# Two modulated transformer layers with sigmoid and differential softmax attention

A Trainium2 kernel in raw Bass, and a series of changes to it. Each change is traced through the code, then its result is given.

The kernel runs two layers over 512 prompt tokens and eight samples of 16 new tokens each, with attention of the samples over cached keys and values. Each engine has its own program, and counted semaphores, several of them started at `HEAD`, order every hand-over between engines and DMA queues. TensorE projects with weights and activations split into a high and a low part, eight PSUM banks hold the results, and VectorE and ScalarE read them out. In the second layer's prompt attention, TensorE's scores pass to VectorE's `maxes`, ScalarE's `exps`, VectorE's `combine`, and back to TensorE's `turn_b` and `values_b`, four units for each of eight pairs. The sample attention then runs with two buffers per cache, and its output rows go through `o_scratch` in DRAM back into `obuf`.

## The inputs

The reference program's inputs, by name, type and shape:

~~~text
x_prompt: float32 [1, 512, 1024]
x_sample: float32 [8, 16, 1024]
c_prompt: float32 [1, 1024]
c_sample: float32 [8, 1024]
cache_a_k: float32 [1, 8, 256, 16, 64]
cache_a_v: float32 [1, 8, 256, 16, 64]
cache_b_k: float32 [8, 256, 8, 2, 64]
cache_b_v: float32 [8, 256, 8, 128]
ln_pre_a: float32 [1, 1024]
ln_post_a: float32 [1, 1024]
mod_w_a: float32 [1, 1024, 3072]
mod_b_a: float32 [1, 3072]
w_in_a: float32 [1, 1024, 4096]
w_out_a: float32 [1, 1024, 1024]
ln_kv: float32 [1024]
mod_w_kv: float32 [1024, 2048]
mod_b_kv: float32 [2048]
w_kv_b: float32 [1024, 2048]
ln_pre_b: float32 [1, 1024]
ln_post_b: float32 [1, 1024]
mod_w_b: float32 [1, 1024, 3072]
mod_b_b: float32 [1, 3072]
w_in_b: float32 [1, 1024, 2048]
w_out_b: float32 [1, 1024, 1024]
lambda_q1: float32 [1, 64]
lambda_k1: float32 [1, 64]
lambda_q2: float32 [1, 64]
lambda_k2: float32 [1, 64]
subln_b: float32 [1, 128]
~~~

## The kernel

This version passes the check below. Parts that the changes do not touch are left out, as marked.

~~~python
import math
from contextlib import ExitStack
import numpy as np
import concourse.bass as bass
from concourse import mybir
from concourse.alu_op_type import AluOpType as ALU
F32 = mybir.dt.float32
BF16 = mybir.dt.bfloat16
F32R = mybir.dt.float32r
ACT = mybir.ActivationFunctionType
AX = mybir.AxisListType
P = 128
D = 1024
KT = D // P
SEQ = 512
NT = SEQ // P
NSEQ = 8
NEW = 16
TT = NT + 1
TOK = TT * P
PAST = 256
PK = PAST // P
KEYS = PAST + NEW
PAIRS = 8
HD = 64
NC = 512
ROWS = 1 + NSEQ
SCALE = HD ** -0.5
EPS = 1e-6
NEG = -1e30
ROT = HD // 4
HALF = ROT // 2
LAMBDA_INIT = 0.8 - 0.6 * math.exp(-0.3)
HEAD = 8
UNITS = [(h, i) for i in (3, 2, 1, 0) for h in (0, 1)]
KB = 256
C_ID, C_SEL, C_EXP, C_EXS, C_COS, C_SIN, C_M0, C_M1 = 0, 128, 137, 265, 393, 433, 473, 474
C_PAIR = 475
C_N = C_PAIR + 2 * P
# ... lines 40 to 60 left out
def mask_table():
    q, k = np.arange(P)[:, None], np.arange(P)[None, :]
    return np.concatenate([
        np.where(k < q, 0.0, NEG), np.where(k // HD <= q // HD, 0.0, NEG),
        np.where(np.arange(NEW)[None, :] < q % NEW, 0.0, NEG), np.eye(P)], axis=1).astype(np.float32)
def build(nc, i, o):
    ctx = ExitStack()
    with ctx:
        def sb(name, shape, dt=F32):
            return ctx.enter_context(nc.sbuf_tensor(name, shape, dt))
        def sem(name):
            return ctx.enter_context(nc.semaphore(name))
        arena = sb("arena", [P, 141 * KB])
        at = [0]
        def region(kb):
            a = arena[:, at[0] * KB:(at[0] + kb) * KB]
            at[0] += kb
            return a
        X, RA, RB, RC, RD, KN = (region(20) for _ in range(6))
        WR, RH = region(16), region(5)
        def tok(r):
            return r.rearrange("p (t n) -> p t n", t=TT)
        def feat(r):
            return r.rearrange("p (k n) -> p k n", k=KT)
        def sub(r, a, n):
            return r[:, int(a * KB):int(a * KB) + n]
        def cut(r, a, /, **dims):
            names = " ".join(dims)
            return sub(r, a, math.prod(dims.values())).rearrange(f"p ({names}) -> p {names}", **dims)
# ... lines 90 to 95 left out
        G = [sb(f"gate_{l}", [P, 2, D]) for l in "ab"]
# ... lines 97 to 117 left out
        def msum(pos):
            return sub(RH, 3, NC) if pos % 2 == 0 else sub(RC, 16, NC) if pos < 4 else sub(X, 16, NC)
# ... lines 120 to 126 left out
        AT = cut(KN, 0, h=2, j=NT, q=NC)
# ... lines 128 to 142 left out
        WTW = P + NEW
# ... lines 144 to 147 left out
        ps = [ctx.enter_context(nc.psum_tensor(f"bank{b}", [P, NC], F32)) for b in range(8)]
# ... lines 149 to 171 left out
        def piece(w, c, s):
            return w.rearrange("(k p) n -> p k n", p=P)[:, 2 * s:2 * s + 2, NC * c:NC * (c + 1)]
# ... lines 174 to 179 left out
        SL = 4
# ... lines 181 to 194 left out
        for pos, m in enumerate(order):
            tasks += [(pos, r) for r in range(1 if mods[m][2] < 4 else 2)]
            task_end.append(len(tasks))
        def tasks_of(ci):
            return [n for n, (pos, _) in enumerate(tasks) if 0 <= ci < 6 and pos in (4 + 2 * ci, 5 + 2 * ci)]
        s_const, s_mask, s_x, s_c, s_vec = sem("const_in"), sem("mask_in"), sem("x_in"), sem("c_in"), sem("vectors_in")
# ... lines 201 to 236 left out
        def wait_slot_used(eng, n):
            ci, s = divmod(n, SL)
            if s == SL - 1:
                eng.wait_ge(s_pj, TT * (ci + 1))
            else:
                eng.wait_ge(s_wu, (SL - 1) * ci + s + 1)
        def wait_read(eng, ci, t):
            for e, v_ in freed[ci, t]:
                eng.wait_ge({"act": s_pjA, "dve": s_pjV}[e], v_)
        def wait_chunk_read(eng, ci):
            for t in (TT - 2, TT - 1):
                wait_read(eng, ci, t)
        STAGES = ("xa", "ka", "qa", "xb", "kb", "qb", "og")
        GROUPS = [("s", 0), ("s", 1)] + [("p", k) for k in range(KT)]
# ... lines 251 to 259 left out
        def tr_done(n, e):
            return sum(e in u for u in uses[:n + 1])
        def wait_tr_read(eng, n):
            for e in uses[n]:
                eng.wait_ge({"act": s_trA, "dve": s_trV}[e], tr_done(n, e))
        def wait_stage_read(eng, st):
            n = tr_of[st][-1][0]
            for e, s_ in (("act", s_trA), ("dve", s_trV)):
                if tr_done(n, e):
                    eng.wait_ge(s_, tr_done(n, e))
        def tr_dst(dst, g):
            kind, k = GROUPS[g]
            return dst[:, k, 0:SEQ] if kind == "p" else dst[:, 4 * k:4 * k + 4, SEQ:TOK]
        def tr_bank(n, g):
            b = ps[n % 4]
            return b[:, :] if GROUPS[g][0] == "p" else b[:, :].rearrange("p (a n) -> p a n", a=4)
        H_BASE = {"xa": 0, "ya": KT, "kv": 2 * KT, "b": 3 * KT, "yb": 4 * KT}
# ... lines 277 to 291 left out
        def _(sp):
            sp.dma_start(cin, i["cT"]).then_inc(s_c, 16)
            sp.dma_start(const[:, :], i["consts"]).then_inc(s_const, 16)
            sp.dma_start(first[0], i["mod_w_a"][0].rearrange("(k p) n -> p k n", p=P)[:, :, 0:NC]).then_inc(s_first[0], 16)
            sp.dma_start(x[:, 0:NT, :], i["x_prompt"].rearrange("b (t p) n -> p (b t) n", p=P)).then_inc(s_x, 16)
            sp.dma_start(x[:, NT, :], i["x_sample"].rearrange("s q n -> (s q) n")).then_inc(s_x, 16)
# ... lines 298 to 305 left out
            def load(n):
                ci, s = divmod(n, SL)
                if n >= 2:
                    sp.wait_ge(s_wlo, n - 1)
                sp.dma_start(wraw[n % 2].rearrange("p (k n) -> p k n", k=2), piece(chunks[ci][1], chunks[ci][2], s))\
                    .then_inc(s_w[n % 2], 16)
# ... lines 312 to 317 left out
            sp.wait_ge(s_maskb, 1)
            for n in range(SL * YA):
                ci, s = divmod(n, SL)
                if n >= 1:
                    sp.wait_ge(s_mu, n)
                for b in range(2):
                    m = order[4 + 2 * ci + b]
                    sp.dma_start(mraw[b], piece(mods[m][1], mods[m][2], s)).then_inc(s_mw[b], 16)
                if 2 <= n + 2 < SL * YA:
                    load(n + 2)
            def gates(l, slots):
                def one(p, b):
                    sp.dma_start(wraw[b].rearrange("p (k n) -> p k n", k=KT), gcols[l][:, :, bass.ts(p, P)]).then_inc(s_gw[l][b], 16)
                sp.wait_ge(s_wlo, slots)
                one(0, 0)
                one(1, 1)
                with sp.Fori(0, PAIRS // 2 - 1) as it:
                    for b in range(2):
                        sp.wait_ge(s_glo[l], it * 2 + (HEAD + b + 1))
                        one(it * 2 + (b + 2), b)
            gates(0, SL * YA)
            sp.wait_ge(s_glo[0], HEAD + PAIRS)
            load(SL * YA)
            load(SL * YA + 1)
            sp.wait_ge(a_or, HEAD + PAIRS)
            sp.wait_ge(s_stored["ak"], 32)
            sp.wait_ge(s_stored["av"], 32)
            with sp.Fori(0, NSEQ // 2) as it:
                for b in range(2):
                    s = it * 2 + b
                    sp.wait_ge(c_kt, s * 4 + (HEAD - 4))
                    sp.dma_start(kc[b], caches["ak"][s]).then_inc(c_k[b], 16)
                    sp.wait_ge(c_av, s * 2 + (HEAD - 2))
                    sp.dma_start(vc[b], caches["av"][s]).then_inc(c_v[b], 16)
                    sp.dma_start(vnew[b][0:NEW, :], av_rows[s]).then_inc(c_vn[b], 16)
            sp.wait_ge(c_z, HEAD + 2 * NSEQ)
            sp.dma_start(x[:, 0:NT, :], i["x_prompt"].rearrange("b (t p) n -> p (b t) n", p=P)).then_inc(s_xr, 16)
            sp.dma_start(x[:, NT, :], i["x_sample"].rearrange("s q n -> (s q) n")).then_inc(s_xr, 16)
            for n in range(SL * YA + 2, SL * B0 + 2):
                load(n)
            for t in range(TT):
                sp.wait_ge(s_x2, t + 1)
                sp.dma_start(x_scratch[:, t, :], x[:, t, :]).then_inc(s_xs, 16)
            for n in range(SL * B0 + 2, SL * YB):
                load(n)
            gates(1, SL * YB)
            sp.wait_ge(s_glo[1], HEAD + PAIRS)
            load(SL * YB)
            load(SL * YB + 1)
            sp.wait_ge(b_or, HEAD + NT * PAIRS)
            sp.wait_ge(s_stored["bv"], 32)
            with sp.Fori(0, NSEQ // 2) as it:
                for b in range(2):
                    s = it * 2 + b
                    sp.wait_ge(d_kt, s * 4 + (HEAD - 4))
                    sp.dma_start(kcb[b], caches["bk"][s]).then_inc(d_k[b], 16)
                    sp.wait_ge(d_o, s + (HEAD - 1))
                    for k in range(PK):
                        sp.dma_start(vcb[b][:, k], caches["bv"][s, :, k].rearrange("p (c n) -> p c n", c=2)).then_inc(d_v[b], 16)
                    sp.dma_start(vnewb[b][0:NEW], bv_rows[s].rearrange("q (c n) -> q c n", c=2)).then_inc(d_vn[b], 16)
            for b in range(2):
                sp.wait_ge(d_out[b], HEAD + 16 * 4 * NSEQ // 2)
            sp.dma_start(obuf[:, NT, :].rearrange("p (g j n) -> p g j n", g=2, j=4),
                         o_scratch.rearrange("s q g j n -> (s q) g j n")).then_inc(s_oin, 16)
            sp.wait_ge(s_tr, tr_of["og"][-1][0] + 1)
            sp.dma_start(x[:, :, :], x_scratch).then_inc(s_xr, 16)
            for n in range(SL * YB + 2, SL * len(chunks)):
                load(n)
            for t in range(TT):
                sp.wait_ge(s_x2, TT + t + 1)
                sp.dma_start(out_p["y"][:, t, :] if t < NT else out_s["y"], x[:, t, :]).then_inc(s_out, 16)
            sp.wait_ge(s_out, 16 * TT)
            sp.wait_ge(s_stored["bk"], 32)
        @block.gpsimd
        def _(pool):
            for s in (a_qz, a_vst, c_q, b_qz, d_q):
                pool.sem_inc(s, HEAD)
            zeros = [0]
            def zero(a):
                zeros[0] += 1
                nc.gpsimd.memset(a, 0.0).then_inc(s_zero, 1)
                pool.wait_ge(s_zero, zeros[0])
            def store(name, src, ci):
                wait_chunk_read(pool, ci)
                pool.dma_start(out_p[name], src[:, 0:NT, :]).then_inc(s_stored[name], 16)
                pool.dma_start(out_s[name], src[:, NT, :]).then_inc(s_stored[name], 16)
# ... lines 404 to 423 left out
            for b in range(2):
                zero(qz[HD:P, b, 0, :])
                zero(qz[0:HD, b, 1, :])
            with pool.Fori(0, PAIRS // 2) as it:
                for b in range(2):
                    p = it * 2 + b
# ... lines 430 to 434 left out
            zero(qb)
            with pool.Fori(0, NSEQ // 2) as it:
                for b in range(2):
                    stage_new(it * 2 + b, b, kT, qT, ktc, qb, c_q, c_z)
            pool.wait_ge(s_rot, 1)
            store("bk", kbn, 9)
            store("bv", vb, 11)
            wait_chunk_read(pool, 13)
            wait_stage_read(pool, "qb")
            pool.wait_ge(s_stored["bk"], 32)
            for b in range(2):
                zero(qz[HD:P, b, 0, :])
# ... lines 447 to 457 left out
        def _(act):
# ... lines 459 to 480 left out
            def h_high(name, k):
                split_ready(act, name, k)
                nc.scalar.activation(hhi[:, k, :], h_src[name][:, k, :], ACT.Copy).then_inc(s_hhi, 1)
# ... lines 484 to 506 left out
            def read_transposes(stage, dst):
                for g, (n, es) in enumerate(tr_of[stage]):
                    if "act" in es:
                        act.wait_ge(s_tr, n + 1)
                        nc.scalar.activation(tr_dst(dst, g), tr_bank(n, g), ACT.Copy).then_inc(s_trA, 1)
            def affine(dst, k, bank, vs):
                nc.scalar.activation(dst, bank, ACT.Identity, bias=modT[:, vs, k, 0:1], scale=modT[:, vs + 1, k, 0:1])\
                    .then_inc(s_trA, 1)
# ... lines 515 to 528 left out
            def g_high(l, p, b):
                act.wait_ge(s_gw[l][b], (p - b) * 8 + 16)
                act.wait_ge(s_g[l], p * 2 + (HEAD - 2))
                nc.scalar.activation(whl[:, b, 0, :], wraw[b], ACT.Copy).then_inc(s_ghi[l], 1)
            def read_g(l, p, half):
                act.wait_ge(s_g[l], p * 2 + (HEAD + half + 1))
                nc.scalar.activation(gT[:, p, 320 * half:320 * (half + 1)], ps[7][:, 0:320], ACT.Copy).then_inc(s_gr[l], 1)
# ... lines 536 to 544 left out
            def read_at(p, u):
# ... lines 546 to 549 left out
                nc.scalar.activation(AT[:, h, 0:q + 1, P * q:P * (q + 1)],
                                     ps[4 + u % 2][:, 0:P * (q + 1)].rearrange("p (j n) -> p j n", j=q + 1),
                                     ACT.Copy).then_inc(a_at, 1)
            def pair_a(p, b, more):
                for u in range(4):
                    sig(p, u + 4)
# ... lines 556 to 572 left out
            def read_k(ktcs, ready, done, s, b):
                for c in (0, 2):
                    act.wait_ge(ready, s * 4 + (HEAD + c + 1))
                    nc.scalar.activation(ktcs[b][:, 2 * c:2 * c + 2, 0:PAST],
                                         ps[0][:, :].rearrange("p (a n) -> p a n", a=2), ACT.Copy).then_inc(done, 1)
            def sig_s(s):
                for g in range(2):
                    act.wait_ge(c_z, s * 2 + (HEAD + g + 1))
                    act.wait_ge(c_t, s * 2 + (HEAD + g - 1))
                    nc.scalar.activation(sbeta[:, g, :], ps[2 + g][:, 0:KEYS], ACT.Sigmoid, scale=SCALE)
                    nc.scalar.activation(sstay[:, g, :], ps[2 + g][:, 0:KEYS], ACT.Sigmoid, scale=-SCALE).then_inc(c_sig, 1)
            def sample_a(s, b, more):
                if more:
                    read_k(ktc, c_kt, c_krA, s + 1, 1 - b)
# ... lines 587 to 609 left out
            def y_root(layer):
                act.wait_ge(s_yv, layer + 1)
                nc.scalar.activation(yvar[:, 2, :], yvar[:, 1, :], ACT.Sqrt).then_inc(s_ysr, 1)
# ... lines 613 to 624 left out
            read_transposes("qb", qbT)
            act.wait_ge(s_stored["bk"], 32)
            wait_stage_read(act, "qb")
            def exps(p, u):
# ... lines 629 to 635 left out
            def read_wt(p, u):
                w = P * (NT - u)
                act.wait_ge(b_t, p * NT + (HEAD + u + 1))
                act.wait_ge(b_o, p * NT + (HEAD + u - 1))
                nc.scalar.activation(wT[:, u % 2, 0:w], ps[4 + u % 2][:, 0:w], ACT.Copy).then_inc(b_wt, 1)
            def read_o(p, u):
                act.wait_ge(b_o, p * NT + (HEAD + u + 1))
                nc.scalar.activation(obuf[:, NT - 1 - u, bass.ts(p, P)], ps[6][:, 0:P], ACT.Copy,
                                     scale=small[:, 34 + 4 * u:35 + 4 * u]).then_inc(b_or, 1)
            def pair_b(p, b, more):
                for u in range(NT):
                    if u < NT - 1:
                        exps(p, u + 1)
                    elif more:
                        exps(p + 1, 0)
                    read_wt(p, u)
                    if u:
                        read_o(p, u - 1)
                    if u == 0 and more:
                        g_high(1, p + 1, 1 - b)
                    if u == 1:
                        read_g(1, p, 0)
                read_o(p, NT - 1)
                read_g(1, p, 1)
            g_high(1, 0, 0)
            exps(0, 0)
            with act.Fori(0, PAIRS // 2 - 1) as it:
                for b in range(2):
                    pair_b(it * 2 + b, b, True)
            pair_b(PAIRS - 2, 0, True)
            pair_b(PAIRS - 1, 1, False)
            def exps_s(s):
                for g in range(2):
                    act.wait_ge(d_nb, s * 2 + (HEAD + g + 1))
                    act.wait_ge(d_wt, s + HEAD)
                    nc.scalar.activation(spr[:, g, :], ps[2 + g][:, 0:KEYS], ACT.Exp, bias=small[:, 18 + g:19 + g],
                                         scale=SCALE, accum_out=small[:, 20 + g:21 + g]).then_inc(d_p, 1)
            def sample_b(s, b, more):
                if more:
                    read_k(ktcb, d_kt, d_krA, s + 1, 1 - b)
                act.wait_ge(d_wt, s + (HEAD + 1))
                act.wait_ge(d_o, s + HEAD)
                nc.scalar.activation(swT[:, 0:2, 0:P], ps[4][:, 0:2 * P].rearrange("p (k n) -> p k n", k=2), ACT.Copy)
                nc.scalar.activation(swT[0:NEW, 2, 0:P], ps[4][0:NEW, 2 * P:3 * P], ACT.Copy).then_inc(d_wtr, 1)
                if more:
                    exps_s(s + 1)
                act.wait_ge(d_o, s + (HEAD + 1))
                act.wait_ge(d_out[b], (s - b) * 32 + HEAD)
                nc.scalar.activation(osb[:, b], ps[5][:, 0:2 * P], ACT.Copy).then_inc(d_or, 1)
                act.wait_ge(d_or, s + (HEAD + 1))
                for j in range(4):
                    act.dma_start(o_scratch[s][:, :, j, :],
                                  osb[32 * j:32 * j + NEW, b].rearrange("p (g n) -> p g n", g=2)).then_inc(d_out[b], 16)
            act.wait_ge(b_or, HEAD + NT * PAIRS)
            act.wait_ge(b_w, HEAD + NT * PAIRS)
            read_k(ktcb, d_kt, d_krA, 0, 0)
            exps_s(0)
            with act.Fori(0, NSEQ // 2 - 1) as it:
                for b in range(2):
                    sample_b(it * 2 + b, b, True)
            sample_b(NSEQ - 2, 0, True)
            sample_b(NSEQ - 1, 1, False)
            act.wait_ge(s_gr[1], HEAD + 2 * PAIRS)
            w_high(SL * YB)
            for b in range(2):
                act.wait_ge(d_out[b], HEAD + 16 * 4 * NSEQ // 2)
            act.wait_ge(d_wt, HEAD + NSEQ)
            for t in range(TT):
                if t == NT:
                    act.wait_ge(s_oin, 16)
                if t >= 2:
                    act.wait_ge(s_oss, t - 1)
                nc.scalar.activation(sq[:, t % 2, :], obuf[:, t, :], ACT.Square).then_inc(s_osq, 1)
            act.wait_ge(s_ov, 1)
# ... lines 710 to 717 left out
        def _(dve):
            chain = [0]
            def link(ins):
                chain[0] += 1
                ins.then_inc(s_dve, 1)
                dve.wait_ge(s_dve, chain[0])
# ... lines 724 to 774 left out
            def h_low(name, k):
                dve.wait_ge(s_hhi, H_BASE[name] + k + 1)
                nc.vector.tensor_tensor(hlo[:, k, :], h_src[name][:, k, :], hhi[:, k, :].bitcast(F32), ALU.subtract)\
                    .then_inc(s_hlo, 1)
            def read(ci):
                kind, c = chunks[ci][0], chunks[ci][2]
                for t in range(TT):
                    for e, v_ in freed[ci, t]:
# ... lines 783 to 790 left out
                        if kind[0] == "y":
                            gate = G[int(ci >= YB)][:, int(t == NT), NC * c:NC * (c + 1)]
                            nc.vector.tensor_tensor(dst, ps[t][:, :], gate, ALU.mult).then_inc(s_pjV, 1)
                        else:
                            nc.vector.tensor_copy(dst, ps[t][:, :]).then_inc(s_pjV, 1)
# ... lines 796 to 841 left out
            def prompt_affine(dst, n, g, vs):
                k = GROUPS[g][1]
                return nc.vector.tensor_scalar(dst[:, k, 0:SEQ], tr_bank(n, g), modT[:, vs + 1, k, 0:1],
                                               modT[:, vs, k, 0:1], ALU.mult, ALU.add)
# ... lines 846 to 852 left out
            def read_transposes(stage, dst):
                for g, (n, es) in enumerate(tr_of[stage]):
                    if "dve" in es:
                        dve.wait_ge(s_tr, n + 1)
                        nc.vector.tensor_copy(tr_dst(dst, g), tr_bank(n, g)).then_inc(s_trV, 1)
# ... lines 858 to 875 left out
            dve.wait_ge(s_stored["ak"], 32)
            def g_low(l, p, b):
                dve.wait_ge(s_ghi[l], p + (HEAD + 1))
                nc.vector.tensor_tensor(whl[:, b, 1, :], wraw[b], whl[:, b, 0, :].bitcast(F32), ALU.subtract)\
                    .then_inc(s_glo[l], 1)
# ... lines 881 to 887 left out
            def mul(p, u):
                w = P * (UNITS[u][1] + 1)
                dve.wait_ge(a_ex, p * 8 + (HEAD + u + 1))
                b = beta[:, u % 4, 0:w - 1]
                nc.vector.tensor_tensor(b, b, ex[:, u % 2, 0:w - 1], ALU.mult).then_inc(a_mul, 1)
            def pair_a(p, b, more):
                mul(p, 3)
                for u in range(4):
# ... lines 896 to 916 left out
            def read_k(ktcs, ready, done, s, b):
                for c in (1, 3):
                    dve.wait_ge(ready, s * 4 + (HEAD + c + 1))
                    nc.vector.tensor_copy(ktcs[b][:, 2 * c:2 * c + 2, 0:PAST],
                                          ps[1][:, :].rearrange("p (a n) -> p a n", a=2)).then_inc(done, 1)
            def diag(bank, rows, off):
                a = bank[rows, 0:NC].rearrange("p (a n) -> p a n", a=4)[:, :, off:off + NEW]
                ap = [list(x_) for x_ in a.ap]
                ap[-2][0] = P + 32
                return bass.AP(a.tensor, a.offset, ap)
            def scans_s(s):
# ... lines 928 to 933 left out
                for g in range(2):
                    dve.wait_ge(c_ex, s * 2 + (HEAD + g + 1))
                    bt = sbeta[:, g, 0:KEYS - 1]
                    nc.vector.tensor_tensor(bt, bt, sex[:, g, 0:KEYS - 1], ALU.mult).then_inc(c_mul, 1)
            def sample_a(s, b, more):
                if more:
                    read_k(ktc, c_kt, c_krV, s + 1, 1 - b)
# ... lines 941 to 953 left out
            sample_a(NSEQ - 2, 0, True)
            sample_a(NSEQ - 1, 1, False)
            w_low(SL * YA)
            dve.wait_ge(c_or, HEAD + 2 * NSEQ)
            for k in range(KT):
# ... lines 959 to 962 left out
            h_low("ya", KT - 1)
            stream(YA, B0)
            def residual(layer):
                dve.wait_ge(s_pjA, freed[(YA, YB)[layer] + 1, TT - 1][0][1])
                link(nc.vector.tensor_tensor(yvar[:, 0, :], ysq[:, 0, :], ysq[:, 1, :], ALU.add))
                nc.vector.tensor_scalar(yvar[:, 1, :], yvar[:, 0, :], 1.0 / D, EPS, ALU.mult, ALU.add).then_inc(s_yv, 1)
                dve.wait_ge(s_ysr, layer + 1)
                link(nc.vector.reciprocal(yvar[:, 0, :], yvar[:, 2, :]))
                dve.wait_ge(s_xr, 32 + 16 * layer)
                dve.wait_ge(s_pjV, freed[(YA, YB)[layer] + 1, TT - 1][1][1])
                for t in range(TT):
                    nc.vector.scalar_tensor_tensor(x[:, t, :], ysb[:, t, :], yvar[:, 0, t:t + 1], x[:, t, :],
# ... lines 975 to 993 left out
            read_transposes("qb", qbT)
            dve.wait_ge(s_stored["bk"], 32)
            def maxes(p, u):
                w = P * (NT - u)
                mx, nb = small[:, 12:14], small[:, 16 + 4 * u:18 + 4 * u]
                dve.wait_ge(b_s, p * NT + (HEAD + u + 1))
                dve.wait_ge(b_nb, p * NT + (HEAD + u))
                for c in range(2):
                    ins = nc.vector.tensor_reduce(small[:, 12 + c:13 + c], ps[2 * (u % 2) + c][:, 0:w], AX.X, ALU.max)
                ins.then_inc(b_mx, 1)
                dve.wait_ge(b_mx, p * NT + (HEAD + u + 1))
                nc.vector.tensor_scalar(nb, mx, -SCALE, None, ALU.mult).then_inc(b_nb, 1)
            def combine(p, u):
                w = P * (NT - u)
                l, r, c1 = 32 + 4 * u, 34 + 4 * u, 48 + u
                dve.wait_ge(b_p, p * (2 * NT) + (HEAD + 2 * u + 2))
                dve.wait_ge(b_or, p * NT + (HEAD + u + 1 - NT))
                nc.vector.reciprocal(small[:, r:r + 2], small[:, l:l + 2]).then_inc(b_rc, 1)
                dve.wait_ge(b_rc, p * NT + (HEAD + u + 1))
                nc.vector.scalar_tensor_tensor(small[:, c1:c1 + 1], small[:, l:l + 1], small[:, r + 1:r + 2], neglam[:, :],
                                               ALU.mult, ALU.mult).then_inc(b_c1, 1)
                dve.wait_ge(b_c1, p * NT + (HEAD + u + 1))
                nc.vector.scalar_tensor_tensor(pr[:, u % 2, 0, 0:w], pr[:, u % 2, 1, 0:w], small[:, c1:c1 + 1],
                                               pr[:, u % 2, 0, 0:w], ALU.mult, ALU.add).then_inc(b_w, 1)
            def pair_b(p, b, more):
                for u in range(NT):
                    combine(p, u)
                    if u < 2:
                        maxes(p, u + 2)
                    elif more:
                        maxes(p + 1, u - 2)
                    if u == 0 and more:
                        g_low(1, p + 1, 1 - b)
            g_low(1, 0, 0)
            maxes(0, 0)
            maxes(0, 1)
            with dve.Fori(0, PAIRS // 2 - 1) as it:
                for b in range(2):
                    pair_b(it * 2 + b, b, True)
            pair_b(PAIRS - 2, 0, True)
            pair_b(PAIRS - 1, 1, False)
            def soft_s(s):
                for g in range(2):
                    dve.wait_ge(d_s, s * 2 + (HEAD + g + 1))
                    nc.vector.tensor_reduce(small[:, 16 + g:17 + g], ps[2 + g][:, 0:KEYS], AX.X, ALU.max).then_inc(d_mx, 1)
                    dve.wait_ge(d_mx, s * 2 + (HEAD + g + 1))
                    nc.vector.tensor_scalar(small[:, 18 + g:19 + g], small[:, 16 + g:17 + g], -SCALE, None, ALU.mult)\
                        .then_inc(d_nb, 1)
                for g in range(2):
                    dve.wait_ge(d_p, s * 2 + (HEAD + g + 1))
                    nc.vector.reciprocal(small[:, 22 + g:23 + g], small[:, 20 + g:21 + g]).then_inc(d_rc, 1)
                    dve.wait_ge(d_rc, s * 2 + (HEAD + g + 1))
                    nc.vector.tensor_tensor(small[:, 24 + g:25 + g], small[:, 22 + g:23 + g], sgn[:, :], ALU.mult).then_inc(d_rs, 1)
                    dve.wait_ge(d_rs, s * 2 + (HEAD + g + 1))
                    nc.vector.tensor_scalar(cmat[:, g, :], const[:, C_PAIR + P * g:C_PAIR + P * (g + 1)],
                                            small[:, 24 + g:25 + g], None, ALU.mult).then_inc(d_cm, 1)
            dve.wait_ge(b_or, HEAD + NT * PAIRS)
            read_k(ktcb, d_kt, d_krV, 0, 0)
            soft_s(0)
            with dve.Fori(0, NSEQ // 2 - 1) as it:
                for b in range(2):
                    read_k(ktcb, d_kt, d_krV, it * 2 + (b + 1), 1 - b)
                    soft_s(it * 2 + (b + 1))
            read_k(ktcb, d_kt, d_krV, NSEQ - 1, 1)
            soft_s(NSEQ - 1)
            w_low(SL * YB)
# ... lines 1060 to 1081 left out
        def _(pe):
            for s in (a_z, a_t, a_av, c_kt, c_z, c_t, c_av, b_s, b_t, b_o, d_kt, d_s, d_wt, d_o, *s_g):
                pe.sem_inc(s, HEAD)
            mm, tp = nc.tensor.matmul, nc.tensor.transpose
            def parts(out, a, w, start, stop):
                (ah, al), (wh, wl) = a, w
                mm(out, ah, wh, start=start, stop=False)
                mm(out, ah, wl, start=False, stop=False)
                return mm(out, al, wh, start=False, stop=stop)
            def second(n):
                pos, r = tasks[n]
                pe.wait_ge(s_msum, pos + 1)
                if n:
                    pe.wait_ge(s_mdone, n)
                m, c = msum(pos), mods[order[pos]][2]
                if c < 4:
                    for f in range(4):
                        last = mm(ps[7][:, ROWS * f:ROWS * (f + 1)], m[:, P * f:P * (f + 1)],
                                  const[:, C_SEL:C_SEL + ROWS], start=True, stop=True)
                else:
                    c0 = (C_EXP, C_EXS)[r]
                    last = mm(ps[7][:, :], const[:, c0:c0 + P], m, start=True, stop=True)
                last.then_inc(s_mout, 1)
            def first_mod(n):
# ... lines 1106 to 1108 left out
                for kk in range(2):
                    for j in range(4):
                        last = mm(ps[5 + n % 2][32 * j:32 * j + 32, :], cT[:, 4 * kk + j, :], first[n][:, 4 * kk + j, :],
                                  start=kk == 0, stop=kk == 1)
                last.then_inc(s_macc, 1)
            def side_mods(ci, s):
                n = SL * ci + s
                if s == 0:
                    pe.wait_ge(s_msum, 4 + 2 * ci)
                for b in range(2):
                    pe.wait_ge(s_mw[b], 16 * (n + 1))
                    for kk in range(2):
                        k = 2 * s + kk
                        j = (k + 2 * b) % 4
                        last = mm(ps[5 + b][32 * j:32 * j + 32, :], cT[:, k, :], mraw[b][:, kk, :],
                                  start=k < 4, stop=k >= 4, skip_group_check=True)
                last.then_inc(s_mu, 1)
            def transposes(stage, src, ready=None, after=None):
                for g, (n, es) in enumerate(tr_of[stage]):
                    if after is not None and g < 4:
                        wait_read(pe, after, n % 4)
                    if n >= 4:
# ... lines 1131 to 1137 left out
                    last.then_inc(s_tr, 1)
            def project(ci, name):
                for s in range(SL):
                    n = SL * ci + s
                    pe.wait_ge(s_wlo, n + 1)
                    w = [whl[:, n % 2, a, :].rearrange("p (k n) -> p k n", k=2) for a in range(2)]
                    for kk in range(2):
                        k = 2 * s + kk
                        pe.wait_ge(s_hlo, H_BASE[name] + k + 1)
                        for t in range(TT):
                            if k == 0 and ci:
                                wait_read(pe, ci - 1, t)
                            tt = slice(P * t, P * (t + 1))
                            last = parts(ps[t][:, :], (hhi[:, k, tt], hlo[:, k, tt]), (w[0][:, kk, :], w[1][:, kk, :]),
                                         k == 0, k == KT - 1)
                            if k == KT - 1:
                                last.then_inc(s_pj, 1)
                    if s < SL - 1:
                        last.then_inc(s_wu, 1)
                    if ci < YA:
                        side_mods(ci, s)
                    todo = tasks_of(ci - 1) if ci < YA else []
                    if s < len(todo):
                        second(todo[s])
            pe.wait_ge(s_silu_c, 1)
            pe.wait_ge(s_const, 16)
            for n in range(4):
                first_mod(n)
                second(n)
            transposes("xa", xh, lambda t: pe.wait_ge(s_xh, t + 1))
            wait_stage_read(pe, "xa")
            for ci in range(A0, YA):
                project(ci, "xa")
            for n in tasks_of(YA - 1):
                second(n)
            transposes("ka", knat, after=5)
            wait_chunk_read(pe, 5)
            transposes("qa", qnat)
            def gate(l, p, b, n):
                half, kq = divmod(n, 4)
                if n == 0:
                    pe.wait_ge(s_glo[l], p + (HEAD + 1))
                if kq == 0:
                    pe.wait_ge(s_gr[l], p * 2 + (HEAD + half))
                w = [whl[:, b, a, :].rearrange("p (k n) -> p k n", k=KT) for a in range(2)]
                for k in (2 * kq, 2 * kq + 1):
                    tt = slice(320 * half, 320 * (half + 1))
                    last = parts(ps[7][:, 0:320], (w[0][:, k, :], w[1][:, k, :]), (hhi[:, k, tt], hlo[:, k, tt]),
                                 k == 0, k == KT - 1)
                if kq == 3:
                    last.then_inc(s_g[l], 1)
# ... lines 1189 to 1192 left out
            def scores_a(p, b, u):
# ... lines 1194 to 1198 left out
                mm(ps[u % 4][:, 0:w], qz[:, b, h, P * q:P * (q + 1)], kT[:, p, 0:w], start=True, stop=True)
                mm(ps[u % 4][:, P * q:w], identb, mask_sb, start=False, stop=True, skip_group_check=True).then_inc(a_z, 1)
            def turn_a(p, u):
                h, q = UNITS[u]
# ... lines 1203 to 1207 left out
            def values_a(p, b):
# ... lines 1209 to 1215 left out
                last.then_inc(a_av, 1)
            def pair_a(p, b, more):
                for u in range(4):
                    scores_a(p, b, u + 4)
                    turn_a(p, u)
                    gate(0, p, b, u)
                for u in range(4):
                    if more:
                        scores_a(p + 1, 1 - b, u)
                    turn_a(p, u + 4)
# ... lines 1226 to 1243 left out
            def scores_s(s, ktcs, b, q, k_read, staged, ready, free, add_mask):
# ... lines 1245 to 1247 left out
                for g in range(2):
# ... lines 1249 to 1254 left out
                    last.then_inc(ready, 1)
            def sample_a(s, b, more):
                if more:
                    turn_k(kc, c_k, c_kt, (c_krA, c_krV), s + 1, 1 - b)
                for g in range(2):
# ... lines 1260 to 1264 left out
                    last.then_inc(c_t, 1)
                if more:
                    scores_s(s + 1, ktc, 1 - b, qb, (c_krA, c_krV), c_q, c_z, c_sig, True)
                pe.wait_ge(c_v[b], (s - b) * 8 + 16)
                pe.wait_ge(c_vn[b], (s - b) * 8 + 16)
                for g in range(2):
                    pe.wait_ge(c_at, s * 2 + (HEAD + g + 1))
                    pe.wait_ge(c_or, s * 2 + (HEAD + g - 1))
                    for a in range(4):
                        pair = slice(P * (4 * g + a), P * (4 * g + a + 1))
                        out = ps[6 + g][:, P * a:P * (a + 1)]
                        for k in range(PK):
                            mm(out, vc[b][:, k, pair], sAT[:, g, k, :], start=k == 0, stop=False)
                        last = mm(out, vnew[b][0:NEW, pair], sAT[0:NEW, g, 2, :], start=False, stop=True)
                    last.then_inc(c_av, 1)
            pe.wait_ge(s_gr[0], HEAD + 2 * PAIRS)
            pe.wait_ge(a_or, HEAD + PAIRS)
            turn_k(kc, c_k, c_kt, (c_krA, c_krV), 0, 0)
            scores_s(0, ktc, 0, qb, (c_krA, c_krV), c_q, c_z, c_sig, True)
            with pe.Fori(0, NSEQ // 2 - 1) as it:
                for b in range(2):
                    sample_a(it * 2 + b, b, True)
            sample_a(NSEQ - 2, 0, True)
            sample_a(NSEQ - 1, 1, False)
            pe.wait_ge(c_at, HEAD + 2 * NSEQ)
            pe.wait_ge(c_krA, HEAD + 2 * NSEQ)
            pe.wait_ge(c_krV, HEAD + 2 * NSEQ)
            for ci in range(YA, B0):
                project(ci, "ya")
            transposes("xb", xh2, lambda t: pe.wait_ge(s_xh, TT + t + 1), after=B0 - 1)
# ... lines 1295 to 1302 left out
            pe.wait_ge(s_zero, 9)
            def scores_b(p, b, u):
                q = NT - 1 - u
                w = P * (q + 1)
                if u == 0:
                    pe.wait_ge(b_qz, p * 2 + (HEAD + 2))
                pe.wait_ge(b_p, p * (2 * NT) + (HEAD + 2 * u - 2))
                for c in range(2):
                    mm(ps[2 * (u % 2) + c][:, 0:w], qz[:, b, c, P * q:P * (q + 1)], kbT[:, p, 0:w], start=True, stop=True)
                    last = mm(ps[2 * (u % 2) + c][:, P * q:w], identb, mask_da, start=False, stop=True, skip_group_check=True)
                last.then_inc(b_s, 1)
            def turn_b(p, u):
                pe.wait_ge(b_w, p * NT + (HEAD + u + 1))
                pe.wait_ge(b_wt, p * NT + (HEAD + u - 1))
                for j in range(NT - u):
                    last = tp(ps[4 + u % 2][:, P * j:P * (j + 1)], pr[:, u % 2, 0, P * j:P * (j + 1)], ident)
                last.then_inc(b_t, 1)
            def values_b(p, u):
                pe.wait_ge(b_wt, p * NT + (HEAD + u + 1))
                pe.wait_ge(b_or, p * NT + (HEAD + u))
                for j in range(NT - u):
                    last = mm(ps[6][:, 0:P], wT[:, u % 2, P * j:P * (j + 1)], vb[:, j, bass.ts(p, P)],
                              start=j == 0, stop=j == NT - 1 - u)
                last.then_inc(b_o, 1)
            def pair_b(p, b, more):
                for u in range(NT):
                    if u < 2:
                        scores_b(p, b, u + 2)
                    elif more:
                        scores_b(p + 1, 1 - b, u - 2)
                    gate(1, p, b, 2 * u)
                    turn_b(p, u)
                    if u:
                        values_b(p, u - 1)
                    gate(1, p, b, 2 * u + 1)
                values_b(p, NT - 1)
            scores_b(0, 0, 0)
            scores_b(0, 0, 1)
            with pe.Fori(0, PAIRS // 2 - 1) as it:
                for b in range(2):
                    pair_b(it * 2 + b, b, True)
            pair_b(PAIRS - 2, 0, True)
            pair_b(PAIRS - 1, 1, False)
            def sample_b(s, b, more):
                if more:
                    turn_k(kcb, d_k, d_kt, (d_krA, d_krV), s + 1, 1 - b)
                pe.wait_ge(d_cm, s * 2 + (HEAD + 2))
                pe.wait_ge(d_wtr, s + HEAD)
                for k in range(3):
                    w = P if k < 2 else NEW
                    for g in range(2):
                        last = mm(ps[4][0:w, P * k:P * (k + 1)], spr[:, g, P * k:P * k + w], cmat[:, g, :],
                                  start=g == 0, stop=g == 1)
                last.then_inc(d_wt, 1)
                if more:
                    scores_s(s + 1, ktcb, 1 - b, qbb, (d_krA, d_krV), d_q, d_s, d_p, False)
                pe.wait_ge(d_v[b], (s - b) * 16 + 32)
                pe.wait_ge(d_vn[b], (s - b) * 8 + 16)
                pe.wait_ge(d_wtr, s + (HEAD + 1))
                pe.wait_ge(d_or, s + HEAD)
                for g in range(2):
                    for k in range(3):
                        w = P if k < 2 else NEW
                        for j in range(4):
                            hh = 4 * g + j
                            v_ = vcb[b][:, k, g, P * j:P * (j + 1)] if k < 2 else vnewb[b][0:NEW, g, P * j:P * (j + 1)]
                            last = mm(ps[5][32 * j:32 * j + 32, P * g:P * (g + 1)], swT[0:w, k, NEW * hh:NEW * hh + 32], v_,
                                      start=k == 0, stop=k == 2, skip_group_check=True)
                last.then_inc(d_o, 1)
            pe.wait_ge(s_zero, 11)
            pe.wait_ge(b_or, HEAD + NT * PAIRS)
            turn_k(kcb, d_k, d_kt, (d_krA, d_krV), 0, 0)
            scores_s(0, ktcb, 0, qbb, (d_krA, d_krV), d_q, d_s, d_p, False)
            with pe.Fori(0, NSEQ // 2 - 1) as it:
                for b in range(2):
                    sample_b(it * 2 + b, b, True)
            sample_b(NSEQ - 2, 0, True)
            sample_b(NSEQ - 1, 1, False)
            pe.wait_ge(d_or, HEAD + NSEQ)
            transposes("og", obuf, lambda t: pe.wait_ge(s_og, TT - t))
            wait_stage_read(pe, "og")
            for ci in range(YB, len(chunks)):
                project(ci, "yb")
_OUTS = [("y_p", (1, SEQ, D)), ("y_s", (NSEQ, NEW, D)), ("ak_p", (1, 1, SEQ, 16, HD)), ("av_p", (1, 1, SEQ, 16, HD)),
         ("bk_p", (1, SEQ, 8, 2, HD)), ("bv_p", (1, SEQ, 8, P)), ("ak_s", (1, NSEQ, NEW, 16, HD)),
         ("av_s", (1, NSEQ, NEW, 16, HD)), ("bk_s", (NSEQ, NEW, 8, 2, HD)), ("bv_s", (NSEQ, NEW, 8, P))]
def kernel(**inputs):
    import concourse.bacc as _bacc
    from concourse.bass_utils import run_bass_kernel_spmd as _run
    a = {k: np.ascontiguousarray(x) for k, x in inputs.items()}
    def columns(rows):
        return np.ascontiguousarray(rows.reshape(-1, KT, P).transpose(2, 0, 1))
# ... lines 1395 to 1405 left out
    ins = {n: nc.dram_tensor(f"in_{n}", x.shape, F32, kind="ExternalInput").ap() for n, x in arrays.items()}
    outs = {n: nc.dram_tensor(f"out_{n}", shape, F32, kind="ExternalOutput").ap() for n, shape in _OUTS}
    ins["x_scratch"] = nc.dram_tensor("x_scratch", (P, TT, D), F32, kind="Internal").ap()
    ins["o_scratch"] = nc.dram_tensor("o_scratch", (NSEQ, NEW, 2, 4, P), F32, kind="Internal").ap()
# ... lines 1410 to 1413 left out
~~~

## The check

Each version is built for the chip and then run in the instruction-level simulator with its race detector on. The run must end, and the outputs must be finite and agree with the reference within bounds. A version can fail by a data race (a PSUM bank conflict among them), a semaphore race, a deadlock, NaN or inf, wrong values, a read of memory that it has not written, or a refusal by the build. The simulator fills memory that was never written with NaN and refuses most reads of bytes that still belong to an earlier tile.

## Change 1, to the kernel above

~~~diff
--- before.py
+++ after.py
@@ -1027,6 +1027,7 @@
             g_low(1, 0, 0)
             maxes(0, 0)
             maxes(0, 1)
+            combine(0, 0)
             with dve.Fori(0, PAIRS // 2 - 1) as it:
                 for b in range(2):
                     pair_b(it * 2 + b, b, True)
@@ -1325,17 +1326,28 @@
                               start=j == 0, stop=j == NT - 1 - u)
                 last.then_inc(b_o, 1)
             def pair_b(p, b, more):
-                for u in range(NT):
-                    if u < 2:
-                        scores_b(p, b, u + 2)
-                    elif more:
-                        scores_b(p + 1, 1 - b, u - 2)
-                    gate(1, p, b, 2 * u)
-                    turn_b(p, u)
-                    if u:
-                        values_b(p, u - 1)
-                    gate(1, p, b, 2 * u + 1)
-                values_b(p, NT - 1)
+                gate(1, p, b, 0)
+                turn_b(p, 0)
+                scores_b(p, b, 2)
+                gate(1, p, b, 1)
+                turn_b(p, 1)
+                values_b(p, 0)
+                gate(1, p, b, 2)
+                scores_b(p, b, 3)
+                gate(1, p, b, 3)
+                turn_b(p, 2)
+                values_b(p, 1)
+                gate(1, p, b, 4)
+                if more:
+                    scores_b(p + 1, 1 - b, 0)
+                gate(1, p, b, 5)
+                turn_b(p, 3)
+                values_b(p, 2)
+                gate(1, p, b, 6)
+                if more:
+                    scores_b(p + 1, 1 - b, 1)
+                gate(1, p, b, 7)
+                values_b(p, 3)
             scores_b(0, 0, 0)
             scores_b(0, 0, 1)
             with pe.Fori(0, PAIRS // 2 - 1) as it:
~~~

The change calls `combine(0, 0)` on VectorE before the pair loop and reorders the TensorE calls in `pair_b`. Two things are to be checked: whether the new TensorE order issues each `scores_b` before a `turn_b` whose `combine` follows the matching `maxes`, and whether `combine` runs exactly once for each pair and unit, so that `pr` and the count of `b_w` are right.

`turn_b(p, u)` waits for `b_w` at `p * NT + (HEAD + u + 1)`, which `combine(p, u)` supplies. On VectorE, the combines of units 1, 2 and 3 stand behind `maxes(p, 2)`, `maxes(p, 3)` and `maxes(p + 1, 0)`. The new TensorE list issues `scores_b(p, b, 2)` before `turn_b(p, 1)`, `scores_b(p, b, 3)` before `turn_b(p, 2)`, and the next pair's unit 0 before `turn_b(p, 3)`. This place holds.

VectorE's `pair_b` still starts with `combine(p, u)` at `u = 0`, so `combine(0, 0)` runs twice. The first run leaves `b_rc` at `HEAD + 1`. In the second, `reciprocal` rewrites `small[:, 34:36]`, yet the wait behind it asks again for `HEAD + 1`, which is already there. The `scalar_tensor_tensor` reads `small[:, 35:36]` with that write still open. The Trainium skill's VectorE page says the drain between two ops does not make such a read safe without a semaphore.

The repeat would also add the second map into `pr` twice and leave `b_w` one ahead, but that instruction comes later in the same call. The race on `small` is met first.

Verdict: it fails with a data race.

Result: the version failed with a data race.

~~~text
RaceCondition: Single-core race (core 0)
READ(small) without proper synchronization with prior op WRITE(small) which is DVE instruction #507, but this READ is only synchronized with DVE instructions through #505.
Prior Instruction I-3537 : DVE Reciprocal wait:S[b_o_read]>=R[DVE_tmp_3534] out=[dt.float32@small_set+34:[[64, 128], [1, 2]]] in=[dt.float32@small_set+32:[[64, 128], [1, 2]]]  update:S[b_reciprocal]++1
[cut]
~~~

## Change 2, to the kernel above

~~~diff
--- before.py
+++ after.py
@@ -366,15 +366,28 @@
             load(SL * YB + 1)
             sp.wait_ge(b_or, HEAD + NT * PAIRS)
             sp.wait_ge(s_stored["bv"], 32)
-            with sp.Fori(0, NSEQ // 2) as it:
-                for b in range(2):
-                    s = it * 2 + b
-                    sp.wait_ge(d_kt, s * 4 + (HEAD - 4))
-                    sp.dma_start(kcb[b], caches["bk"][s]).then_inc(d_k[b], 16)
-                    sp.wait_ge(d_o, s + (HEAD - 1))
-                    for k in range(PK):
-                        sp.dma_start(vcb[b][:, k], caches["bv"][s, :, k].rearrange("p (c n) -> p c n", c=2)).then_inc(d_v[b], 16)
-                    sp.dma_start(vnewb[b][0:NEW], bv_rows[s].rearrange("q (c n) -> q c n", c=2)).then_inc(d_vn[b], 16)
+            def rows_out(s, b):
+                sp.wait_ge(d_or, s + (HEAD + 1))
+                for j in range(4):
+                    sp.dma_start(o_scratch[s][:, :, j, :],
+                                 osb[32 * j:32 * j + NEW, b].rearrange("p (g n) -> p g n", g=2)).then_inc(d_out[b], 16)
+            def load_caches(first, b, out):
+                s = first + b
+                sp.wait_ge(d_kt, s * 4 + (HEAD - 4))
+                sp.dma_start(kcb[b], caches["bk"][s]).then_inc(d_k[b], 16)
+                sp.wait_ge(d_o, s + (HEAD - 1))
+                for k in range(PK):
+                    sp.dma_start(vcb[b][:, k], caches["bv"][s, :, k].rearrange("p (c n) -> p c n", c=2)).then_inc(d_v[b], 16)
+                sp.dma_start(vnewb[b][0:NEW], bv_rows[s].rearrange("q (c n) -> q c n", c=2)).then_inc(d_vn[b], 16)
+                if out:
+                    rows_out(first + (b - 2), b)
+            load_caches(0, 0, False)
+            load_caches(0, 1, False)
+            with sp.Fori(1, NSEQ // 2) as it:
+                for b in range(2):
+                    load_caches(it * 2, b, True)
+            rows_out(NSEQ - 2, 0)
+            rows_out(NSEQ - 1, 1)
             for b in range(2):
                 sp.wait_ge(d_out[b], HEAD + 16 * 4 * NSEQ // 2)
             sp.dma_start(obuf[:, NT, :].rearrange("p (g j n) -> p g j n", g=2, j=4),
@@ -682,10 +695,6 @@
                 act.wait_ge(d_o, s + (HEAD + 1))
                 act.wait_ge(d_out[b], (s - b) * 32 + HEAD)
                 nc.scalar.activation(osb[:, b], ps[5][:, 0:2 * P], ACT.Copy).then_inc(d_or, 1)
-                act.wait_ge(d_or, s + (HEAD + 1))
-                for j in range(4):
-                    act.dma_start(o_scratch[s][:, :, j, :],
-                                  osb[32 * j:32 * j + NEW, b].rearrange("p (g n) -> p g n", g=2)).then_inc(d_out[b], 16)
             act.wait_ge(b_or, HEAD + NT * PAIRS)
             act.wait_ge(b_w, HEAD + NT * PAIRS)
             read_k(ktcb, d_kt, d_krA, 0, 0)
~~~

The change moves the `osb` to `o_scratch` transfers from the ScalarE queue to the sync queue, two samples behind the cache loads. Two things are to be checked: whether no wait on `d_kt` or `d_o` in `load_caches` depends on a `rows_out` queued behind it, and whether ScalarE rewrites `osb[:, b]` only after `d_out[b]` shows that the earlier transfers from it have ended.

`load_caches` for sample s waits for `d_kt` at `HEAD + 4 * (s - 1)` and `d_o` at `HEAD + s - 1`, both reached by TensorE's work on sample s - 2. That work needs loads already queued, and `d_or` at `HEAD + s - 2`, which is ScalarE's copy of sample s - 3. The copy waits on rows up to sample s - 5, sent in the call for s - 3. `rows_out` of s - 2 stands behind the loads of s; its copy needs loads through s - 1 and the rows of s - 4, sent in the call for s - 2. Every wait points backward along the sync queue.

ScalarE's wait on `d_out[b]` is `(s - b) * 32 + HEAD`, so 64 per earlier sample of the slot. `rows_out` sends four transfers of 16 and starts only after `d_or` shows that sample's copy. At each threshold no later transfer of the slot has been issued, so the full count means all have ended.

The loop sends samples 0 to 5 and the tail 6 and 7. Each slot gains 256, matching `16 * 4 * NSEQ // 2` before `o_scratch` is read.

Verdict: it passes the check.

Result: the version passed the check.

## Change 3, on top of change 2

~~~diff
--- before.py
+++ after.py
@@ -695,6 +695,10 @@
                 act.wait_ge(d_o, s + (HEAD + 1))
                 act.wait_ge(d_out[b], (s - b) * 32 + HEAD)
                 nc.scalar.activation(osb[:, b], ps[5][:, 0:2 * P], ACT.Copy).then_inc(d_or, 1)
+                act.wait_ge(d_or, s + (HEAD + 1))
+                for j in range(4):
+                    act.dma_start(o_scratch[s][:, :, j, :],
+                                  osb[32 * j:32 * j + NEW, b].rearrange("p (g n) -> p g n", g=2)).then_inc(d_out[b], 16)
             act.wait_ge(b_or, HEAD + NT * PAIRS)
             act.wait_ge(b_w, HEAD + NT * PAIRS)
             read_k(ktcb, d_kt, d_krA, 0, 0)
~~~

The change adds `osb` to `o_scratch` transfers on the ScalarE queue in `sample_b`, while `rows_out` on the sync queue stays. Two things are to be checked: whether any two writes to the same rows of `o_scratch` are ordered, and whether each threshold on `d_out[b]` is reached only after every transfer that it stands for, from either queue, has ended.

`rows_out(s, b)` on the sync queue waits for `d_or` at `s + (HEAD + 1)` and then writes `o_scratch[s][:, :, j, :]` for four values of `j`. The added ScalarE lines wait for the same `d_or` count and write the same four destinations. For sample 0, ScalarE issues its four right after its copy, and sync issues its four inside `load_caches(2, 0, True)`. Before them sync waits on `d_kt`, `d_o` and `d_or`, none of which a transfer to `o_scratch` raises. The Trainium skill's DMA page gives the completion semaphore as the ordering that a kernel author has, and between these two queues only a waited one orders two DMAs. The two writes of each row block are therefore unordered, a data race.

Each sample now adds 128 to `d_out[b]`, while `(s - b) * 32 + HEAD` still counts 64. ScalarE's own four transfers can satisfy it while sync's four still read `osb[:, b]`, and the final 256 is reached after half of the traffic.

That second fault needs a rewrite of `osb` by sample 2, whose `vcb` loads stand just ahead of `rows_out(0, 0)` on the sync queue. The double write of sample 0 is met first.

Verdict: it fails with a data race.

Result: the version failed with a data race.

~~~text
RaceCondition: Single-core race (core 0)
WRITE(o_scratch) without proper synchronization with prior op WRITE(o_scratch) that updates d_o_out0 to 24, but this WRITE only waited on d_o_out0 >= 8. Both are SDMA packets (numbered per (queue, engine) ring, over the whole run, in the order their producers registered them): prior is packets on HWDGE queue of Activation (qActDynamicHW) engines 0,1,2,3,4,5,6,7,8,9,10,11,12,13,14,15 (#0 on engine 0); current is packets on HWDGE queue of SP (qSPDynamicHW) engines 0,1,2,3,4,5,6,7,8,9,10,11,12,13,14,15 (#182 on engine 0): different DMA queues, and nothing but a waited semaphore orders packets acr [cut]
[cut]
~~~
